# A change to a kernel

A Trainium2 kernel in Tile. Each change is traced through the code before it is run; then its result is given, and at the end why.

## The reference

~~~python
import math
import jax, jax.numpy as jnp
from jax import lax
import numpy as np
D_MODEL = 1024
BATCH = 1
SEQ = 2048
DEPTH = 1
DEC_BATCH = 1
DEC_SEQ = 32
PAST_LEN = 1024
CHUNK = 64
N_HEADS = 8
N_KV = 2
HEAD_DIM = 128
ATT_W = N_HEADS * HEAD_DIM
KV_W = N_KV * HEAD_DIM
ROT_FRAC = 4
ROPE_THETA = 500000.0
IDX_HEADS = 8
IDX_DIM = 64
TOPK_MAX = 256
CONV_W = 3
CONV_DIM = D_MODEL
Q_BLOCK = 128
EPS = 1e-6
SPLIT_SIZES = (ATT_W, KV_W, KV_W, ATT_W, IDX_HEADS * IDX_DIM, IDX_DIM, IDX_HEADS,
               CONV_DIM, CONV_DIM, CONV_DIM, CONV_DIM, D_MODEL, D_MODEL)
PROJ_W = 4 * ATT_W // 2 + 2 * KV_W + IDX_HEADS * IDX_DIM + IDX_DIM + IDX_HEADS + 4 * CONV_DIM + 2 * D_MODEL
kernel_name = "hybrid_streaming_dsa_shortconv_step"
def rms_norm(x, g):
    xf = x.astype(jnp.float32)
    y = xf * lax.rsqrt(jnp.mean(xf * xf, axis=-1, keepdims=True) + EPS)
    return (y * g.astype(jnp.float32)).astype(x.dtype)
def partial_rope(x, pos):
    dh = x.shape[-1]
    rot = dh // ROT_FRAC
    half = rot // 2
    inv = ROPE_THETA ** (-2.0 * jnp.arange(half, dtype=jnp.float32) / rot)
    ang = pos.astype(jnp.float32)[:, None] * inv[None, :]
    cos = jnp.cos(ang)[:, None, :]
    sin = jnp.sin(ang)[:, None, :]
    xr = x[..., :rot].astype(jnp.float32)
    x1, x2 = xr[..., :half], xr[..., half:]
    out = jnp.concatenate([x1 * cos - x2 * sin, x2 * cos + x1 * sin], axis=-1)
    return jnp.concatenate([out.astype(x.dtype), x[..., rot:]], axis=-1)
def sparse_attention(q, qi, wi, q_pos, k, v, ki, k_pos, topk):
    B, Q = q.shape[0], q.shape[1]
    logits = jnp.einsum('bqhd,bsd->bqhs', qi, ki).astype(jnp.float32) * (IDX_DIM ** -0.5)
    score = jnp.einsum('bqh,bqhs->bqs', wi.astype(jnp.float32) * (IDX_HEADS ** -0.5),
                       jax.nn.relu(logits))
    admissible = (k_pos[None, :] // CHUNK) <= (q_pos[:, None] // CHUNK)
    score = jnp.where(admissible[None], score, -jnp.inf)
    _, idx = lax.top_k(score, topk)
    valid = admissible[jnp.arange(Q)[None, :, None], idx]
    bidx = jnp.arange(B)[:, None, None]
    kg = k[bidx, idx]
    vg = v[bidx, idx]
    qg = q.reshape(B, Q, N_KV, N_HEADS // N_KV, HEAD_DIM)
    s = jnp.einsum('bqhgd,bqkhd->bqhgk', qg, kg).astype(jnp.float32) * (HEAD_DIM ** -0.5)
    s = jnp.where(valid[:, :, None, None, :], s, -jnp.inf)
    p = jax.nn.softmax(s, axis=-1).astype(v.dtype)
    o = jnp.einsum('bqhgk,bqkhd->bqhgd', p, vg)
    return o.reshape(B, Q, ATT_W)
def encoder_layer(x, c, pos, past_k, past_v, past_ki, conv_state,
                  w_ada, b_ada, norm_g, w_in, q_norm_g, k_norm_g, conv_w, w_pa, w_pb, w_out):
    B, T, _ = x.shape
    P = past_k.shape[1]
    mod = jax.nn.silu(c) @ w_ada + b_ada
    shift, scale, gate = jnp.split(mod, 3, axis=-1)
    h = rms_norm(x, norm_g) * (1.0 + scale[:, None, :]) + shift[:, None, :]
    proj = h @ w_in
    (q, k, v, za, qi, ki, wi, u, bg, cg, zb, ga, gb) = jnp.split(
        proj, list(np.cumsum(SPLIT_SIZES)[:-1]), axis=-1)
    q = partial_rope(rms_norm(q.reshape(B, T, N_HEADS, HEAD_DIM), q_norm_g), pos)
    k = partial_rope(rms_norm(k.reshape(B, T, N_KV, HEAD_DIM), k_norm_g), pos)
    v = v.reshape(B, T, N_KV, HEAD_DIM)
    qi = partial_rope(qi.reshape(B, T, IDX_HEADS, IDX_DIM), pos)
    ki = partial_rope(ki[:, :, None, :], pos)[:, :, 0, :]
    k_all = jnp.concatenate([past_k, k], axis=1)
    v_all = jnp.concatenate([past_v, v], axis=1)
    ki_all = jnp.concatenate([past_ki, ki], axis=1)
    L = P + T
    k_pos = jnp.arange(L, dtype=jnp.int32)
    topk = min(TOPK_MAX, L // 4)
    qb = min(Q_BLOCK, T)
    nb = T // qb
    def to_blocks(a):
        return jnp.moveaxis(a.reshape((B, nb, qb) + a.shape[2:]), 1, 0)
    o = lax.map(lambda args: sparse_attention(args[0], args[1], args[2], args[3],
                                              k_all, v_all, ki_all, k_pos, topk),
                (to_blocks(q), to_blocks(qi), to_blocks(wi), pos.reshape(nb, qb)))
    o = jnp.moveaxis(o, 0, 1).reshape(B, T, ATT_W)
    a_out = (o * jax.nn.silu(za)) @ w_pa
    cv = cg * u
    cp = jnp.concatenate([conv_state, cv], axis=1)
    y_conv = conv_w[0] * cp[:, 0:T]
    for j in range(1, CONV_W):
        y_conv = y_conv + conv_w[j] * cp[:, j:j + T]
    b_out = (bg * y_conv * jax.nn.silu(zb)) @ w_pb
    new_conv = cp[:, -(CONV_W - 1):]
    merged = jax.nn.sigmoid(ga) * a_out + jax.nn.sigmoid(gb) * b_out
    y = x + gate[:, None, :] * (merged @ w_out)
    return y, k, v, ki, new_conv
def setup_inputs(seed: int = 0) -> dict:
    key = jax.random.key(seed)
    ks = jax.random.split(key, 20)
    f = jnp.float32
    nrm = lambda k, shape, s: jax.random.normal(k, shape, f) * s
    return {
        "x_prompt": nrm(ks[0], (BATCH, SEQ, D_MODEL), 1.0),
        "x_sample": nrm(ks[1], (DEC_BATCH, DEC_SEQ, D_MODEL), 1.0),
        "cache_k": nrm(ks[2], (DEC_BATCH, PAST_LEN, N_KV, HEAD_DIM), 1.0),
        "cache_v": nrm(ks[3], (DEC_BATCH, PAST_LEN, N_KV, HEAD_DIM), 1.0),
        "cache_idx_k": nrm(ks[4], (DEC_BATCH, PAST_LEN, IDX_DIM), 1.0),
        "state_conv": nrm(ks[5], (DEC_BATCH, CONV_W - 1, CONV_DIM), 1.0),
        "c_prompt": nrm(ks[6], (BATCH, D_MODEL), 1.0),
        "c_sample": nrm(ks[7], (DEC_BATCH, D_MODEL), 1.0),
        "w_ada": nrm(ks[8], (D_MODEL, 3 * D_MODEL), 0.5 * D_MODEL ** -0.5),
        "b_ada": nrm(ks[9], (3 * D_MODEL,), 0.01),
        "norm_g": 1.0 + nrm(ks[10], (D_MODEL,), 0.02),
        "w_in": nrm(ks[11], (D_MODEL, PROJ_W), D_MODEL ** -0.5),
        "q_norm_g": 1.0 + nrm(ks[12], (HEAD_DIM,), 0.02),
        "k_norm_g": 1.0 + nrm(ks[13], (HEAD_DIM,), 0.02),
        "conv_w": nrm(ks[14], (CONV_W, CONV_DIM), CONV_W ** -0.5),
        "w_pa": nrm(ks[15], (ATT_W, D_MODEL), ATT_W ** -0.5),
        "w_pb": nrm(ks[16], (CONV_DIM, D_MODEL), CONV_DIM ** -0.5),
        "w_out": nrm(ks[17], (D_MODEL, D_MODEL), D_MODEL ** -0.5),
    }
def reference(x_prompt, x_sample, cache_k, cache_v, cache_idx_k, state_conv, c_prompt, c_sample,
              w_ada, b_ada, norm_g, w_in, q_norm_g, k_norm_g, conv_w, w_pa, w_pb, w_out):
    dt = x_prompt.dtype
    yp = x_prompt
    for _ in range(DEPTH):
        yp, k_p, v_p, ki_p, conv_p = encoder_layer(
            yp, c_prompt, jnp.arange(SEQ, dtype=jnp.int32),
            jnp.zeros((BATCH, 0, N_KV, HEAD_DIM), dt), jnp.zeros((BATCH, 0, N_KV, HEAD_DIM), dt),
            jnp.zeros((BATCH, 0, IDX_DIM), dt), jnp.zeros((BATCH, CONV_W - 1, CONV_DIM), dt),
            w_ada, b_ada, norm_g, w_in, q_norm_g, k_norm_g, conv_w, w_pa, w_pb, w_out)
    ys = x_sample
    for _ in range(DEPTH):
        ys, k_s, v_s, ki_s, conv_s = encoder_layer(
            ys, c_sample, PAST_LEN + jnp.arange(DEC_SEQ, dtype=jnp.int32),
            cache_k, cache_v, cache_idx_k, state_conv,
            w_ada, b_ada, norm_g, w_in, q_norm_g, k_norm_g, conv_w, w_pa, w_pb, w_out)
    return (yp, ys, k_p, v_p, ki_p, conv_p, k_s, v_s, ki_s, conv_s)
_drawn_inputs = setup_inputs
def setup_inputs(seed=0):
    import zlib
    import numpy as np
    out = dict(_drawn_inputs(seed))
    spreads = {}
    factors = {'cache_k': 7.457,
     'cache_v': 5.783,
     'cache_idx_k': 6.604,
     'state_conv': 2.8,
     'b_ada': 2.865,
     'q_norm_g': 8.0,
     'k_norm_g': 2.766}
    for name, (base, spread) in spreads.items():
        noise = np.random.default_rng([zlib.crc32(name.encode()), seed]).standard_normal(out[name].shape)
        drawn = base * np.exp(spread * noise) if base else spread * noise
        out[name] = __import__('jax').numpy.asarray(drawn.astype(out[name].dtype))
    for name, factor in factors.items():
        out[name] = (out[name] * factor).astype(out[name].dtype)
    return out
~~~

## The kernel

This version passes the check below. Parts that the changes do not touch are left out, as marked.

~~~python
import math
from contextlib import ExitStack
import numpy as np
import concourse.bass as bass
import concourse.tile as tile
from concourse import mybir
from concourse._compat import with_exitstack
F32 = mybir.dt.float32
F32R = mybir.dt.float32r
BF16 = mybir.dt.bfloat16
I32 = mybir.dt.int32
AF = mybir.ActivationFunctionType
ALU = mybir.AluOpType
AX = mybir.AxisListType
PSUM = bass.MemoryType.PSUM
DRAM = bass.MemoryType.DRAM
P = 128
D = 1024
KT = 8
SEQ = 2048
NS = 32
PAST = 1024
LS = PAST + NS
NTOK = SEQ + NS
NB = 16
EPS = 1e-6
SCALE = 128 ** -0.5
NEG = -1e30
INADM = -3.0e38
TAKEN = -3.3e38
HUGE = 3.0e38
# ... lines 32 to 37 stand in the diff
    def __init__(self, **kw):
        self.__dict__.update(kw)
def cuts(n, unit=P, most=4):
    k = n // unit
    parts = []
    m = -(-k // most)
    for i in range(m):
        parts.append((k // m + (1 if i < k % m else 0)) * unit)
    out, o = [], 0
    for w in parts:
        out.append((o, w))
        o += w
    return out
# ... lines 51 to 65 left out
def body(ctx, tc, x_prompt, x_sample, cache_k, cache_v, cache_idx_k, state_conv, c_prompt, c_sample,
# ... lines 67 to 69 left out
    V, S, G, T = nc.vector, nc.scalar, nc.gpsimd, nc.tensor
    load = nc.sync.dma_start
    store = nc.sync.dma_start
    uid = [0]
    def nm(s):
        uid[0] += 1
        return f"{s}_{uid[0]}"
    cp = ctx.enter_context(tc.tile_pool(name="cp", bufs=1))
    dp = ctx.enter_context(tc.tile_pool(name="dp", bufs=1, space=DRAM))
    q_d = dp.tile([NTOK, 1024], F32, name="q_d", tag="q_d")
    k_d = dp.tile([NTOK, 256], F32, name="k_d", tag="k_d")
    v_d = dp.tile([NTOK, 256], F32, name="v_d", tag="v_d")
# ... lines 82 to 84 left out
    z_d = dp.tile([KT, P, NTOK], F32, name="z_d", tag="z_d")
    a_d = dp.tile([KT, P, NTOK], F32, name="a_d", tag="a_d")
# ... lines 87 to 89 left out
    m_d = [dp.tile([P, P * (b + 1)], BF16, name=f"m_d{b}", tag=f"m_d{b}") for b in range(NB)]
    ms_d = dp.tile([NS, LS], BF16, name="ms_d", tag="ms_d")
    ident = cp.tile([P, P], F32, name="ident")
# ... lines 93 to 100 left out
    ones = cp.tile([P, P], F32, name="ones")
# ... lines 102 to 110 left out
    amod = cp.tile([P, KT, 2], F32, name="amod")
    bmod = cp.tile([P, KT, 2], F32, name="bmod")
# ... lines 113 to 122 left out
    def x_rows(t):
        return x_prompt[0, t * P:(t + 1) * P] if t < NB else x_sample[0]
    def rsqrt_mean(dst, ss, n, width, tmp):
        G.tensor_scalar(tmp, ss, 1.0 / n, EPS, ALU.mult, ALU.add)
        G.tensor_tensor(dst, tmp, half[:tmp.shape[0], :width], ALU.pow)
    def split(hi, lo, src, eng=None):
        S.copy(hi, src)
        (eng or V).tensor_tensor(lo, src, hi.bitcast(F32), ALU.subtract)
# ... lines 131 to 135 left out
        pt = env.pst.tile([P, 512], F32, name=nm("pt"), tag="pt")
# ... lines 137 to 141 left out
    def index_steps(env, b, full):
        smp = b == NB
        n = NS if smp else P
        L = LS if smp else P * (b + 1)
        keys = env.kiS if smp else env.kiT
        parts = [(0, 352), (352, 352), (704, 352)] if smp else cuts(L)
        ip, pst, psi, small = env.ip, env.pst, env.psi, env.small
        st = {}
        steps = []
        def prep(g):
            qd = ip.tile([P, 4, 2, 64], F32, name=nm("qd"), tag="qd", bufs=2)
            src = qi_d[b * P:b * P + n, 256 * g:256 * g + 256].rearrange("t (h d) -> t h d", h=4)
            load(qd[:n, :, 0, :], src)
            load(qd[:n, :, 1, :], src)
            qh = st["qh"] = ip.tile([P, 4, P], F32R, name=nm("qh"), tag="qh", bufs=2)
            ql = st["ql"] = ip.tile([P, 4, P], F32R, name=nm("ql"), tag="ql", bufs=2)
            pt = pst.tile([P, 4, P], F32, name=nm("pt"), tag="pt")
            for h in range(4):
                T.transpose(pt[:, h, :n], qd[:n, h].rearrange("p a d -> p (a d)"), ident[:n, :n])
            split(qh[:, :, :n], ql[:, :, :n], pt[:, :, :n])
            if g == 0:
                st["sc"] = ip.tile([P, SEQ], F32, name=nm("sc"), tag="sc", bufs=2)
        def score(h, o, w):
            qh, ql, sc = st["qh"], st["ql"], st["sc"]
            pi = psi.tile([P, 512], F32, name=nm("pi"), tag="pi")
# ... lines 167 to 179 left out
        def close():
            if not smp:
                V.memset(st["sc"][0:64, L - 64:L], INADM)
# ... lines 183 to 188 left out
            mb = ip.tile([P, SEQ], F32, name=nm("low"), tag="low").bitcast(BF16)
            V.tensor_scalar(mb[:n, :L], st["sc"][:n, :L], TAKEN, NEG, ALU.is_gt, ALU.mult)
# ... lines 191 to 198 left out
        p_ = 257.0 / l0
# ... lines 200 to 204 left out
            ga = st["low"] = ip.tile([P, SEQ], F32, name=nm("low"), tag="low")
# ... lines 206 to 219 left out
            V.tensor_scalar(st["low"][:n, :L], st["sc"][:n, :L], t, None, ALU.is_ge, ALU.add, accum_out=dst)
# ... lines 221 to 230 left out
        def pick():
            w, sc, low = st["w"], st["sc"], st["low"]
# ... lines 233 to 266 left out
            V.tensor_scalar(low[:n, :L], low[:n, :L], kk, None, ALU.is_le)
            V.scalar_tensor_tensor(low[:n, :L], sc[:n, :L], v, low[:n, :L], ALU.is_equal, ALU.mult)
            V.scalar_tensor_tensor(low[:n, :L], sc[:n, :L], v, low[:n, :L], ALU.is_gt, ALU.add)
            mb = sc[:, :SEQ].bitcast(BF16)
            V.tensor_scalar(mb[:n, :L], low[:n, :L], 1.0, -NEG, ALU.subtract, ALU.mult)
            store(ms_d if smp else m_d[b], mb[:n, :L])
        def late(f):
            with tc.high_priority(-LATE):
                f()
        steps.append((0.1, lambda: late(bracket)))
        for i in range(ROUNDS):
# ... lines 278 to 283 stand in the diff
        hp = p1.enter_context(tc.tile_pool(name="hp", bufs=1))
        wp = p1.enter_context(tc.tile_pool(name="wp", bufs=2))
        fp = p1.enter_context(tc.tile_pool(name="fp", bufs=1))
# ... lines 287 to 299 stand in the diff
            row = small()
            V.tensor_copy(row[:2, :256], pa[:2, :256])
            for f in range(2):
                o = (i * 2 + f) * 2
                T.transpose(pm[:, o:o + 2], row[:2, f * P:(f + 1) * P], ident[:2, :2])
        def ada_bias(pm, f0, f1):
            V.tensor_tensor(mod[:, f0:f1, :], pm[:, 2 * f0:2 * f1].rearrange("p (f v) -> p f v", v=2),
                            vecs[:, f0:f1].unsqueeze(2).to_broadcast([P, f1 - f0, 2]), ALU.add)
        def start():
            pt = pst.tile([P, 512], F32, name=nm("pt"), tag="pt")
            T.transpose(pt[:, :88], raw, ident[:88, :88])
            V.tensor_copy(vecs, pt[:, :88])
            ct = small()[:, :16]
            S.activation(ct, vecs[:, 56:72], AF.Tanh, scale=0.5)
# ... lines 314 to 321 stand in the diff
            V.memset(tail, 0.0)
            V.tensor_copy(tail[:, :, 2:4].rearrange("p k j -> p j k"), vecs[:, 72:88].rearrange("p (j k) -> p j k", j=2))
# ... lines 324 to 330 stand in the diff
            pt = pst.tile([P, 512], F32, name=nm("pt"), tag="pt")
            T.transpose(pt[:16, :P], gt, ident)
            gs = small()
            V.tensor_copy(gs[:16, :P], pt[:16, :P])
            store(gate_d.rearrange("v (f p) -> (v f) p", p=P), gs[:16, :P])
        def tables():
            load(rowc, rows_in.rearrange("(o d) -> o d", o=1).broadcast_to([P, 32]))
            load(ropet[:, 0:NB, :], rope[0:SEQ, :].rearrange("(t p) c -> p t c", p=P))
            load(ropet[:NS, 16, :], rope[SEQ:, :])
            load(gq, q_norm_g.rearrange("(o d) -> o d", o=1).broadcast_to([P, P]))
# ... lines 341 to 372 stand in the diff
        for ct in range(KT):
            for nme, c0 in (("za", CZA), ("ga", CGA), ("gb", CGB), ("cg", CCG), ("u", CU), ("bg", CBG), ("zb", CZB)):
                FEAT.append((nme, ct, c0 + ct * P))
        wseq = ([c for _, c in TOK] + [[(c0, P)] for _, _, c0 in FEAT]) * 2
        wraw, wspl = {}, {}
        def w_load(i):
            if i in wraw or i >= len(wseq):
                return
            r, o = [], 0
            for (c0, w) in wseq[i]:
                for a in range(0, w, P):
                    b_ = min(P, w - a)
                    rt = wp.tile([P, KT, P], F32, name=nm("wr"), tag="wr", bufs=3)
                    load(rt[:, :, :b_], w_in[:, c0 + a:c0 + a + b_].rearrange("(kt p) c -> p kt c", p=P))
                    r.append((rt, o, b_))
                    o += b_
            wraw[i] = r
# ... lines 390 to 414 left out
        def norm_stage1(pm, n):
            sq = small()
# ... lines 417 to 436 left out
                    pm = psm.tile([P, 512], F32, name=nm("pm"), tag="pm")
# ... lines 438 to 487 left out
        def feat_steps(hb, w0):
# ... lines 489 to 493 left out
            def emit(i, j):
# ... lines 495 to 497 left out
                pm = psm.tile([P, 512], F32, name=nm("pm"), tag="pm")
# ... lines 499 to 508 left out
                        cv = st["cv"] = fp.tile([P, 1060], F32, name=nm("cv"), tag="cv")
# ... lines 510 to 514 left out
                elif nme == "u":
                    cv = st["cv"]
# ... lines 517 to 534 left out
                elif nme == "zb":
                    y = st["y"]
                    th = small()
# ... lines 538 to 542 left out
                else:
                    if j == 0:
                        st["gt", i] = fp.tile([P, 1056], F32, name=nm("gt"), tag="gt", bufs=2)
# ... lines 546 to 549 left out
                    if last:
                        dst = {"za": z_d, "ga": ga_d, "gb": gb_d}[nme]
                        store(dst[ct, :, tb:tb + ntk], g[:, :ntk])
            nf = len(FEAT)
            todo = [(i, j) for i in range(nf - 2) for j in range(len(chunks))]
            todo += [(i, j) for j in range(len(chunks)) for i in (nf - 2, nf - 1)]
            for i, j in todo:
                steps.append((1.0, lambda i=i, j=j: emit(i, j)))
            return steps
        def early_masks():
            for b in range(2):
                mb = ip.tile([P, SEQ], F32, name=nm("low"), tag="low").bitcast(BF16)
# ... lines 562 to 580 stand in the diff
                side.append((4, gate_rows))
                side.append((1, early_masks))
            else:
                ck = ip.tile([P, 8, 64], F32, name="ck", tag="qd", bufs=2)
# ... lines 585 to 606 stand in the diff
            vlo = kp.tile([P, NB, 256], F32R, name="vlo")
            def kv_tile(ksrc, vsrc, j, n):
                kt_ = ap_.tile([P, 512], F32, name=nm("kv"), tag="kv")
                load(kt_[:n, 0:256], ksrc)
                load(kt_[:n, 256:512], vsrc)
                split(vhi[:n, j, :], vlo[:n, j, :], kt_[:n, 256:512])
                pt = pst.tile([P, 512], F32, name=nm("pt"), tag="pt")
                for g in range(2):
# ... lines 615 to 654 stand in the diff
                            for k, (o, w) in enumerate(grp):
                                T.matmul(ps[:, k, :w], st["qh"][:, col:col + P], khi[:, g, o:o + w], start=True, stop=False)
                                T.matmul(ps[:, k, :w], st["qh"][:, col:col + P], klo[:, g, o:o + w], start=False, stop=False)
                                T.matmul(ps[:, k, :w], st["ql"][:, col:col + P], khi[:, g, o:o + w], start=False, stop=True)
                            o, w = grp[0]
                            if len(grp) == 2 and grp[1][1] == w:
                                ops = [(ps[:, :, :w], o, 2, w)]
# ... lines 662 to 704 stand in the diff
                    dg = ap_.tile([P, 2, 256], F32R, name=nm("dg"), tag="dg")
                    for k in range(2):
                        G.tensor_tensor(dg[:, k, :].rearrange("p (i q) -> p i q", i=2), ident.unsqueeze(1).to_broadcast([P, 2, P]),
# ... lines 708 to 746 stand in the diff
            gp = p3.enter_context(tc.tile_pool(name="gp", bufs=1))
            ep = p3.enter_context(tc.tile_pool(name="ep", bufs=2))
            psm = p3.enter_context(tc.tile_pool(name="psm3", bufs=6, space=PSUM))
            gate = gp.tile([P, 2, D], F32, name="gate")
            for v in range(2):
                load(gate[:, v, :], gate_d[v:v + 1, :].broadcast_to([P, D]))
            def w_get(src, c0, w):
                rt = wp.tile([P, KT, 256], F32, name=nm("wr"), tag="wr")
                load(rt[:, :, :w], src[:, c0:c0 + w].rearrange("(kt p) c -> p kt c", p=P))
                hi = wp.tile([P, KT, 256], F32R, name=nm("wh"), tag="wh")
                lo = wp.tile([P, KT, 256], F32R, name=nm("wl"), tag="wl")
# ... lines 758 to 760 left out
            for (t0, gn) in groups:
# ... lines 762 to 773 left out
                for c in range(KT):
# ... lines 775 to 779 left out
                    for nme, w_ in (("a", w_pa), ("b", w_pb)):
# ... lines 781 to 783 left out
                        for (o, w) in halves:
                            ps = psm.tile([P, 512], F32, name=nm("ps"), tag="ps")
# ... lines 786 to 792 left out
                tl = [(i * P, P) for i in range(4)] + ([(512, NS)] if gn > 512 else [])
                for cc in range(4):
                    whi, wlo = w_get(w_out, cc * 256, 256)
                    for (o, n) in tl:
                        smp = o == 512
                        xsrc = x_sample[0] if smp else x_prompt[0, t0 + o:t0 + o + n]
                        ydst = y_s[0] if smp else y_p[0, t0 + o:t0 + o + n]
                        xt = ep.tile([P, 256], F32, name=nm("x"), tag="x", bufs=4)
                        load(xt[:n], xsrc[:, cc * 256:(cc + 1) * 256])
                        ps = psm.tile([P, 512], F32, name=nm("ps"), tag="ps")
                        for kt in range(KT):
                            T.matmul(ps[:n, :256], mh[:, kt, o:o + n], whi[:, kt, :], start=(kt == 0), stop=False)
                            T.matmul(ps[:n, :256], mh[:, kt, o:o + n], wlo[:, kt, :], start=False, stop=False)
                            T.matmul(ps[:n, :256], ml[:, kt, o:o + n], whi[:, kt, :], start=False, stop=(kt == KT - 1))
                        yt = ep.tile([P, 256], F32, name=nm("yt"), tag="yt", bufs=4)
                        V.tensor_tensor(yt[:n], ps[:n, :256], gate[:n, 1 if smp else 0, cc * 256:(cc + 1) * 256], ALU.mult)
                        V.tensor_tensor(yt[:n], yt[:n], xt[:n], ALU.add)
                        store(ydst[:, cc * 256:(cc + 1) * 256], yt[:n])
    def general():
        with ExitStack() as pg:
            ip = pg.enter_context(tc.tile_pool(name="gip", bufs=1))
            psi = pg.enter_context(tc.tile_pool(name="gpsi", bufs=2, space=PSUM))
# ... lines 815 to 821 stand in the diff
                kt_ = ip.tile([P, 64], F32, name=nm("gk"), tag="gk", bufs=2)
                if t <= NB:
                    load(kt_[:n], ki_d[t * P:t * P + n, :])
                    idx_key(env, kiT if t < NB else kiS, t * P if t < NB else PAST, kt_[:n], n)
                else:
                    j = t - NB - 1
                    load(kt_, cache_idx_k[0, j * P:(j + 1) * P, :])
                    idx_key(env, kiS, j * P, kt_, P)
# ... lines 830 to 838 stand in the diff
    with tc.tile_pool(name="flp", bufs=1, space=PSUM) as flp:
        pf = flp.tile([P, 512], F32, name="pf")
        T.matmul(pf[:1, 0:1], flag, ones[:, 0:1], start=True, stop=True)
        V.tensor_copy(fi, pf[:1, 0:1])
    rv = nc.values_load(fi[0:1, 0:1], min_val=0, max_val=20 * P)
    with tc.If(rv > 0):
        general()
_INS = ["x_prompt", "x_sample", "cache_k", "cache_v", "cache_idx_k", "state_conv", "c_prompt", "c_sample",
        "w_ada", "b_ada", "norm_g", "w_in", "q_norm_g", "k_norm_g", "conv_w", "w_pa", "w_pb", "w_out"]
_OUTS = [(1, SEQ, D), (1, NS, D), (1, SEQ, 2, P), (1, SEQ, 2, P), (1, SEQ, 64), (1, 2, D),
         (1, NS, 2, P), (1, NS, 2, P), (1, NS, 64), (1, 2, D)]
def _consts():
# ... lines 851 to 858 left out
    rows = np.zeros(32, np.float32)
# ... lines 860 to 862 left out
def kernel(**inputs):
# ... lines 864 to 869 left out
    for name, a in src.items():
        a = np.ascontiguousarray(a)
        arrays[f"in_{name}_dram"] = a
        args.append(nc.dram_tensor(f"in_{name}_dram", a.shape, mybir.dt.from_np(a.dtype), kind="ExternalInput").ap())
    for i, shape in enumerate(_OUTS):
        args.append(nc.dram_tensor(f"out_{i}_dram", shape, F32, kind="ExternalOutput").ap())
# ... lines 876 to 879 left out
~~~

## The check

Each version is built for the chip and then run in the instruction-level simulator with its race detector on. The run must end, and the outputs must be finite and agree with the reference within bounds. A version can fail by a data race, a semaphore race, a deadlock, NaN or inf, wrong values, a read of memory that it has not written, or a refusal by the build. The simulator fills memory that was never written with NaN and refuses most reads of bytes that still belong to an earlier tile. Tile gives a tile its slot at its first write; tiles of one tag take their slots in the order in which the code first writes them, while other ready work may be reordered; a deadlock over slots is found when the kernel is built.

## Change 1, to the kernel above

~~~diff
--- before.py
+++ after.py
@@ -32,6 +32,7 @@
 ROUNDS = 11
 LATE = 4000
 ACT_EVERY = 2
+AHEAD = 2
 CQ, CK, CV, CZA, CQI, CKI, CWI = 0, 1024, 1280, 1536, 2560, 3072, 3136
 CU, CBG, CCG, CZB, CGA, CGB = 3144, 4168, 5192, 6216, 7240, 8264
 class Env:
@@ -278,6 +279,91 @@
             steps.append((L / 1000.0, lambda i=i: late(lambda: bisect(i))))
         steps.append((9 * L / 1000.0, lambda: late(pick)))
         return steps
+    def sample_steps(env):
+        steps = []
+        def group(g):
+            st = {}
+            parts = [(0, 512), (512, 512), (1024, 32)]
+            a_s = a_d[4 * g:4 * g + 4, :, SEQ:].rearrange("h p t -> p h t")
+            def rows(src_c, src_n, c):
+                t = env.small()
+                if c < 2:
+                    load(t.rearrange("p (j d) -> p j d", j=4), src_c[0, 512 * c:512 * c + 512, g, :].rearrange("(j p) d -> p j d", p=P))
+                else:
+                    load(t[:NS, 0:P], src_n[SEQ:, g * P:(g + 1) * P])
+                return t
+            def prep():
+                box = env.ip.tile([P, SEQ], F32, name=nm("box"), tag="sc", bufs=2)
+                st["s"], st["q"], st["m"] = box[:, 0:LS], box[:, LS:LS + P], box[:, LS + P:LS + P + LS // 2].bitcast(BF16)
+                for h in range(4):
+                    load(st["m"][h * NS:(h + 1) * NS, :], ms_d)
+                q = env.small()
+                load(q[:NS], q_d[SEQ:, 512 * g:512 * g + 512])
+                pt = env.pst.tile([P, 512], F32, name=nm("pt"), tag="pt")
+                for h in range(4):
+                    T.transpose(pt[:, h * NS:(h + 1) * NS], q[:NS, h * P:(h + 1) * P], ident[:NS, :NS])
+                S.copy(st["q"], pt[:, :P])
+                st["w"] = env.ip.tile([P, 64], F32, name=nm("w"), tag="w", bufs=2)
+            def logits(c):
+                o, n = parts[c]
+                kr = rows(cache_k, k_d, c)
+                pt = env.pst.tile([P, 512], F32, name=nm("pt"), tag="pt")
+                for j in range(-(-n // P)):
+                    m = min(P, n - j * P)
+                    T.transpose(pt[:, j * P:j * P + m], kr[:m, j * P:(j + 1) * P], ident[:m, :m])
+                kt_ = env.small()
+                S.copy(kt_[:, :n], pt[:, :n])
+                ps = env.psi.tile([P, 512], F32, name=nm("ps"), tag="pi")
+                T.matmul(ps[:, :n], st["q"], kt_[:, :n], start=True, stop=True)
+                w = st["w"]
+                V.tensor_tensor_reduce(st["s"][:, o:o + n], ps[:, :n], st["m"][:, o:o + n], 1.0, -3.0e38 if c == 0 else w[:, c - 1:c], ALU.add, ALU.max, w[:, c:c + 1])
+            def softmax():
+                w = st["w"]
+                V.tensor_scalar(w[:, 3:4], w[:, 2:3], -SCALE, None, ALU.mult)
+                S.activation(st["s"], st["s"], AF.Exp, bias=w[:, 3:4], scale=SCALE, accum_out=w[:, 4:5])
+                V.reciprocal(w[:, 5:6], w[:, 4:5])
+                st["po"] = env.psm.tile([P, 512], F32, name=nm("po"), tag="pm")
+            def weigh(c):
+                o, n = parts[c]
+                vr = rows(cache_v, v_d, c)
+                pt = env.pst.tile([P, 512], F32, name=nm("pt"), tag="pt")
+                nj = -(-n // P)
+                for j in range(nj):
+                    m = min(P, n - j * P)
+                    T.transpose(pt[:m, j * P:(j + 1) * P], st["s"][:, o + j * P:o + j * P + m], ident)
+                m = min(P, n)
+                p_ = env.small()
+                S.copy(p_[:m, :nj * P], pt[:m, :nj * P])
+                for j in range(nj):
+                    m = min(P, n - j * P)
+                    T.matmul(st["po"][:, 0:P], vr[:m, j * P:(j + 1) * P], p_[:m, j * P:(j + 1) * P], start=(c == 0 and j == 0), stop=(c == 2))
+            def close():
+                po = st["po"]
+                dg = env.small()
+                V.tensor_scalar(dg[:, 0:P], ident, st["w"][:, 5:6], None, ALU.mult)
+                T.matmul(po[:, P:2 * P], ones, dg[:, 0:P], start=True, stop=True)
+                a = env.small()
+                S.copy(a[:, 0:P], po[:, 0:P])
+                V.tensor_tensor(a[:, 0:P], a[:, 0:P], po[:, P:2 * P], ALU.mult)
+                store(a_s, a[:, 0:P].rearrange("p (h q) -> p h q", h=4))
+            def gate():
+                z = env.small()
+                load(z[:, 0:P].rearrange("p (h q) -> p h q", h=4), z_d[4 * g:4 * g + 4, :, SEQ:].rearrange("h p t -> p h t"))
+                load(z[:, P:2 * P].rearrange("p (h q) -> p h q", h=4), a_s)
+                G.tensor_tensor(z[:, 0:P], z[:, 0:P], z[:, P:2 * P], ALU.mult)
+                store(a_s, z[:, 0:P].rearrange("p (h q) -> p h q", h=4))
+            steps.append((1.0, prep))
+            for c in range(3):
+                steps.append((1.5, lambda c=c: logits(c)))
+            steps.append((1.0, softmax))
+            for c in range(3):
+                steps.append((1.5, lambda c=c: weigh(c)))
+            steps.append((1.0, close))
+            gates.append(gate)
+        gates = []
+        group(0)
+        group(1)
+        return steps, gates
     pix = ExitStack()
     ip = pix.enter_context(tc.tile_pool(name="ip", bufs=1))
     with ExitStack() as p1:
@@ -287,13 +373,18 @@
         psm = p1.enter_context(tc.tile_pool(name="psm", bufs=4, space=PSUM))
         psi = p1.enter_context(tc.tile_pool(name="psi", bufs=2, space=PSUM))
         pst = p1.enter_context(tc.tile_pool(name="pst", bufs=2, space=PSUM))
-        hhi = hp.tile([P, KT, 1056], F32R, name="hhi")
-        hlo = hp.tile([P, KT, 1056], F32R, name="hlo")
+        adas = [hp.tile([P, KT * 1056], F32, name=f"ada{i}", tag=("hhi", "hlo")[i]) for i in range(2)]
+        def ada_buf(i):
+            if i < 8:
+                return adas[i // 4][:, (i % 4) * 2048:(i % 4) * 2048 + 2048].rearrange("p (k c) -> p k c", k=KT)
+            return ip.tile([P, KT, 256], F32, name=nm("wada"), tag=("sc", "sc", "low")[i % 3], bufs=(2, 2, 1)[i % 3])
+        def ada_load(i):
+            w = ada_buf(i)
+            load(w, w_ada[:, i * 256:(i + 1) * 256].rearrange("(kt p) c -> p kt c", p=P))
+            return w
         kiT = hp.tile([P, SEQ], F32R, name="kiT")
         kiS = hp.tile([P, LS], F32R, name="kiS")
-        def ada(i, pm):
-            w = ip.tile([P, KT, 256], F32, name=nm("wada"), tag=("sc", "sc", "low")[i % 3], bufs=(2, 2, 1)[i % 3])
-            load(w, w_ada[:, i * 256:(i + 1) * 256].rearrange("(kt p) c -> p kt c", p=P))
+        def ada(i, pm, w):
             pa = psm.tile([P, 512], F32, name=nm("pa"), tag="pm")
             for kt in range(KT):
                 T.matmul(pa[:2, :256], cs[:, kt, :], w[:, kt, :], start=(kt == 0), stop=(kt == KT - 1))
@@ -314,8 +405,8 @@
             V.scalar_tensor_tensor(ct, ct, 1.0, vecs[:, 56:72], ALU.add, ALU.mult)
             V.tensor_scalar(cs.rearrange("p k v -> p v k"), ct.rearrange("p (v k) -> p v k", v=2), 0.5, None, ALU.mult)
             pm = psi.tile([P, 512], F32, name=nm("pm"), tag="pi")
-            for i in (0, 4, 1, 5, 2, 6, 3, 7):
-                ada(i, pm)
+            for i in ADA:
+                ada(i, pm, adaw[i])
             ada_bias(pm, 0, 16)
             V.tensor_copy(bmod, mod[:, 0:8, :])
             V.scalar_tensor_tensor(amod, mod[:, 8:16, :], 1.0, vecs[:, 24:32].unsqueeze(2).to_broadcast([P, 8, 2]), ALU.add, ALU.mult)
@@ -324,7 +415,7 @@
         def gate_rows():
             pm = psi.tile([P, 512], F32, name=nm("pm"), tag="pi")
             for i in range(8, 12):
-                ada(i, pm)
+                ada(i, pm, ada_load(i))
             ada_bias(pm, 16, 24)
             gt = small()[:, :16]
             V.tensor_scalar(gt.rearrange("p (v f) -> p f v", v=2), mod[:, 16:24, :], 0.25, None, ALU.mult)
@@ -341,32 +432,31 @@
             load(gk, k_norm_g.rearrange("(o d) -> o d", o=1).broadcast_to([P, P]))
         def small(w=512, rows=P):
             return fp.tile([P, 512], F32, name=nm("sm"), tag="sm", bufs=5)
-        def mk_h(tiles):
-            pairs = [tiles[i:i + 2] for i in range(0, len(tiles), 2)]
-            for pi, pr in enumerate(pairs):
-                xs = []
-                for xi, (t, n, off) in enumerate(pr):
-                    xtag = ("gt", "gt", "y", "cv")[2 * (pi % 2) + xi]
-                    xt = fp.tile([P, D], F32, name=nm("x"), tag=xtag, bufs=1 if xtag == "cv" else 2)
-                    load(xt[:n, :D], x_rows(t))
-                    sq = fp.tile([P, D], BF16, name=nm("sq"), tag="sq")
-                    st = fp.tile([P, 4], F32, name=nm("st"), tag="st", bufs=4)
-                    S.activation(sq[:n, :D], xt[:n, :D], AF.Square, accum_out=st[:n, 0:1])
-                    rsqrt_mean(st[:n, 2:3], st[:n, 0:1], float(D), 1, st[:n, 1:2])
-                    V.tensor_scalar(xt[:n, :D], xt[:n, :D], st[:n, 2:3], None, ALU.mult)
-                    xs.append(xt)
-                n0 = pr[0][1]
-                tot = sum(n for _, n, _ in pr)
-                off = pr[0][2]
-                vsel = 0 if pr[0][0] < NB else 1
-                for kt in range(KT):
-                    pt = (pst, psi)[kt % 2].tile([P, 512], F32, name=nm("pt"), tag=("pt", "pi")[kt % 2])
-                    for i, (t, n, _) in enumerate(pr):
-                        T.transpose(pt[:, i * P:i * P + n], xs[i][:n, kt * P:(kt + 1) * P], ident[:n, :n])
-                    f = small()
-                    V.tensor_scalar(f[:, :tot], pt[:, :tot], amod[:, kt, vsel:vsel + 1], bmod[:, kt, vsel:vsel + 1], ALU.mult, ALU.add)
-                    split(hhi[:, kt, off:off + tot], hlo[:, kt, off:off + tot], f[:, :tot], eng=(V, G)[kt % 2])
-        env = Env(ip=ip, fp=fp, pst=pst, psi=psi, small=small, kiT=kiT, kiS=kiS)
+        def x_rows_in(pi, pr):
+            xs = []
+            for xi, (t, n, off) in enumerate(pr):
+                xtag = ("gt", "gt", "y", "cv")[2 * (pi % 2) + xi]
+                xt = fp.tile([P, D], F32, name=nm("x"), tag=xtag, bufs=1 if xtag == "cv" else 2)
+                load(xt[:n, :D], x_rows(t))
+                sq = fp.tile([P, D], BF16, name=nm("sq"), tag="sq")
+                st = fp.tile([P, 4], F32, name=nm("st"), tag="st", bufs=4)
+                S.activation(sq[:n, :D], xt[:n, :D], AF.Square, accum_out=st[:n, 0:1])
+                rsqrt_mean(st[:n, 2:3], st[:n, 0:1], float(D), 1, st[:n, 1:2])
+                V.tensor_scalar(xt[:n, :D], xt[:n, :D], st[:n, 2:3], None, ALU.mult)
+                xs.append(xt)
+            return xs
+        def mk_h(pr, xs):
+            tot = sum(n for _, n, _ in pr)
+            off = pr[0][2]
+            vsel = 0 if pr[0][0] < NB else 1
+            for kt in range(KT):
+                pt = (pst, psi)[kt % 2].tile([P, 512], F32, name=nm("pt"), tag=("pt", "pi")[kt % 2])
+                for i, (t, n, _) in enumerate(pr):
+                    T.transpose(pt[:, i * P:i * P + n], xs[i][:n, kt * P:(kt + 1) * P], ident[:n, :n])
+                f = small()
+                V.tensor_scalar(f[:, :tot], pt[:, :tot], amod[:, kt, vsel:vsel + 1], bmod[:, kt, vsel:vsel + 1], ALU.mult, ALU.add)
+                split(hhi[:, kt, off:off + tot], hlo[:, kt, off:off + tot], f[:, :tot], eng=(V, G)[kt % 2])
+        env = Env(ip=ip, fp=fp, pst=pst, psi=psi, psm=psm, small=small, kiT=kiT, kiS=kiS)
         TOK = [("i0", [(CQI, 256), (CWI, 8)]), ("i1", [(CQI + 256, 320)]), ("k", [(CK, 256)]), ("v", [(CV, 256)])]
         TOK += [(f"q{i}", [(CQ + 256 * i, 256)]) for i in range(4)]
         FEAT = []
@@ -562,19 +652,34 @@
                 V.memset(mb[:, :P * (b + 1)], 0.0)
                 V.memset(mb[0:64, P * (b + 1) - 64:P * (b + 1)], NEG)
                 store(m_d[b], mb[:, :P * (b + 1)])
-        start()
         nw = len(TOK) + len(FEAT)
+        ADA = (0, 4, 1, 5, 2, 6, 3, 7)
+        adaw = {}
         for hb in range(2):
             tiles = [(hb * 8 + i, P, i * P) for i in range(8)]
             if hb:
                 tiles.append((NB, NS, 1024))
-            w_load(hb * nw)
-            mk_h(tiles[:2])
+            pairs = [tiles[i:i + 2] for i in range(0, len(tiles), 2)]
+            if hb == 0:
+                for i in ADA[:5]:
+                    adaw[i] = ada_load(i)
+                xs = x_rows_in(0, pairs[0])
+                for i in ADA[5:]:
+                    adaw[i] = ada_load(i)
+                w_load(0)
+                start()
+                hhi = hp.tile([P, KT, 1056], F32R, name="hhi", tag="hhi")
+                hlo = hp.tile([P, KT, 1056], F32R, name="hlo", tag="hlo")
+            else:
+                w_load(nw)
+                xs = x_rows_in(0, pairs[0])
+            mk_h(pairs[0], xs)
             w_split(hb * nw)
-            w_load(hb * nw + 1)
             if hb == 0:
                 tables()
-            mk_h(tiles[2:])
+            for pi in range(1, len(pairs)):
+                mk_h(pairs[pi], x_rows_in(pi, pairs[pi]))
+            w_load(hb * nw + 1)
             tok_phase(tiles, hb * nw)
             side = []
             if hb == 0:
@@ -585,22 +690,27 @@
                 load(ck, cache_idx_k[0].rearrange("(j p) d -> p j d", p=P))
                 for j in range(8):
                     side.append((0.2, lambda j=j: idx_key(env, kiS, j * P, ck[:, j, :], P)))
-            for b in (range(2, 8) if hb == 0 else range(8, 17)):
+            for b in ([2, 3, 4, 5, 6, 7] if hb == 0 else [16, 8, 9, 10, 11, 12, 13, 14, 15]):
                 side += index_steps(env, b, False)
+                if b == 10:
+                    steps, gates = sample_steps(env)
+                    side += steps
             weave(feat_steps(hb, hb * nw + len(TOK)), side)
+        for f in gates:
+            f()
         pt = pst.tile([P, 512], F32, name=nm("pt"), tag="pt")
         T.transpose(pt[:32, :P], cvlast, ident)
         cl = small()
         V.tensor_copy(cl[:32, :P], pt[:32, :P])
         store(conv_p[0].rearrange("j (k p) -> (j k) p", p=P), cl[0:16, :P])
         store(conv_s[0].rearrange("j (k p) -> (j k) p", p=P), cl[16:32, :P])
-    def attention():
+    def attention(ipx=None):
         with ExitStack() as p2:
             kp = p2.enter_context(tc.tile_pool(name="kp", bufs=1))
             ap_ = p2.enter_context(tc.tile_pool(name="ap", bufs=2))
             psq = p2.enter_context(tc.tile_pool(name="psq", bufs=2, space=PSUM))
-            pst = p2.enter_context(tc.tile_pool(name="pst2", bufs=2, space=PSUM))
-            pso = p2.enter_context(tc.tile_pool(name="pso", bufs=2, space=PSUM))
+            pst = p2.enter_context(tc.tile_pool(name="pst2", bufs=3, space=PSUM))
+            pso = p2.enter_context(tc.tile_pool(name="pso", bufs=1, space=PSUM))
             khi = kp.tile([P, 2, SEQ], F32R, name="khi")
             klo = kp.tile([P, 2, SEQ], F32R, name="klo")
             vhi = kp.tile([P, NB, 256], F32R, name="vhi")
@@ -615,40 +725,42 @@
                     T.transpose(pt[:, g * P:g * P + n], kt_[:n, g * P:(g + 1) * P], ident[:n, :n])
                 src = pt[:, 0:256].rearrange("p (g s) -> p g s", g=2)[:, :, :n]
                 split(khi[:, :, j * P:j * P + n], klo[:, :, j * P:j * P + n], src)
+            count = [0]
             def block(b):
-                smp = b == NB
-                n = NS if smp else P
-                L = LS if smp else P * (b + 1)
+                L = P * (b + 1)
                 r0 = b * P
                 st = {}
-                nj = 9 if smp else b + 1
-                parts = [(0, 352), (352, 352), (704, 352)] if smp else cuts(L)
+                nj = b + 1
+                parts = cuts(L)
                 groups = [parts[i:i + 2] for i in range(0, len(parts), 2)]
                 def prep():
                     q = ap_.tile([P, 1024], F32, name=nm("q"), tag="q", bufs=1)
-                    load(q[:n], q_d[r0:r0 + n, :])
+                    load(q, q_d[r0:r0 + P, :])
                     mk = st["mk"] = ap_.tile([P, SEQ], BF16, name=nm("mk"), tag="mk")
-                    if smp:
-                        for h in range(4):
-                            load(mk[h * NS:(h + 1) * NS, :L], ms_d)
-                    else:
-                        load(mk[:, :L], m_d[b])
+                    load(mk[:, :L], m_d[b])
                     qh = ap_.tile([P, 8 * P], F32R, name=nm("qh"), tag="qh")
                     ql = ap_.tile([P, 8 * P], F32R, name=nm("ql"), tag="ql")
                     for g in range(2):
                         pt = pst.tile([P, 512], F32, name=nm("pt"), tag="pt")
                         for h in range(4):
-                            T.transpose(pt[:, h * n:(h + 1) * n], q[:n, (4 * g + h) * P:(4 * g + h + 1) * P], ident[:n, :n])
-                        split(qh[:, g * 4 * n:(g + 1) * 4 * n], ql[:, g * 4 * n:(g + 1) * 4 * n], pt[:, :4 * n])
+                            T.transpose(pt[:, h * P:(h + 1) * P], q[:, (4 * g + h) * P:(4 * g + h + 1) * P], ident)
+                        split(qh[:, g * 512:(g + 1) * 512], ql[:, g * 512:(g + 1) * 512], pt)
                     st["qh"], st["ql"] = qh, ql
                 def qk(pr):
                     if pr == 0:
                         prep()
-                    sm = ap_.tile([P, 2, SEQ], F32, name=nm("s"), tag="s")
-                    sc = ap_.tile([P, 24], F32, name=nm("sc"), tag="sc", bufs=4)
+                    sc = ap_.tile([P, 24], F32, name=nm("sc"), tag="sc", bufs=5)
+                    g = pr // 2
+                    sms = []
+                    spare = count[0] % 3 == 2 and count[0] > 6 and ipx is not None
+                    count[0] += 1
                     for i in range(2):
+                        if spare:
+                            sm = ipx.tile([P, SEQ], F32, name=nm("s"), tag="sc", bufs=2)
+                        else:
+                            sm = ap_.tile([P, SEQ], F32, name=nm("s"), tag="s", bufs=4)
+                        sms.append(sm)
                         col = (2 * pr + i) * P
-                        g = i if smp else pr // 2
                         ci = 0
                         for grp in groups:
                             ps = psq.tile([P, 2, 512], F32, name=nm("ps"), tag="ps")
@@ -662,43 +774,35 @@
                             else:
                                 ops = [(ps[:, k:k + 1, :w], o, 1, w) for k, (o, w) in enumerate(grp)]
                             for src, o, nn, w in ops:
-                                out = sm[:, i, o:o + nn * w].rearrange("p (a b) -> p a b", a=nn)
+                                out = sm[:, o:o + nn * w].rearrange("p (a b) -> p a b", a=nn)
                                 mk = st["mk"][:, o:o + nn * w].rearrange("p (a b) -> p a b", a=nn)
                                 V.tensor_tensor_reduce(out, src, mk, 1.0, -3.0e38 if ci == 0 else sc[:, i * 8 + ci - 1:i * 8 + ci], ALU.add, ALU.max, sc[:, i * 8 + ci:i * 8 + ci + 1])
                                 ci += 1
                         c1 = i * 8 + ci - 1
                         V.tensor_scalar(sc[:, 16 + i:17 + i], sc[:, c1:c1 + 1], -SCALE, None, ALU.mult)
-                        S.activation(sm[:, i, :L], sm[:, i, :L], AF.Exp, bias=sc[:, 16 + i:17 + i], scale=SCALE, accum_out=sc[:, 18 + i:19 + i])
+                        S.activation(sm[:, :L], sm[:, :L], AF.Exp, bias=sc[:, 16 + i:17 + i], scale=SCALE, accum_out=sc[:, 18 + i:19 + i])
                     V.reciprocal(sc[:, 20:22], sc[:, 18:20])
-                    st[pr] = (sm, sc)
+                    st[pr] = (sms, sc)
                 def pv(pr):
-                    sm, sc = st.pop(pr)
+                    sms, sc = st.pop(pr)
                     po = pso.tile([P, 512], F32, name=nm("po"), tag="po")
-                    po2 = pso.tile([P, 512], F32, name=nm("po"), tag="po") if smp else None
+                    g = pr // 2
                     for j0 in range(0, nj, 2):
                         js = list(range(j0, min(j0 + 2, nj)))
-                        m = P if not smp else min(P, L - j0 * P)
                         pt = pst.tile([P, 512], F32, name=nm("pt"), tag="pt")
                         for jj, j in enumerate(js):
-                            m = min(P, L - j * P)
                             for i in range(2):
-                                T.transpose(pt[:m, (2 * jj + i) * P:(2 * jj + i + 1) * P], sm[:, i, j * P:j * P + m], ident)
+                                T.transpose(pt[:, (2 * jj + i) * P:(2 * jj + i + 1) * P], sms[i][:, j * P:(j + 1) * P], ident)
                         w = 256 * len(js)
-                        m = min(P, L - j0 * P)
                         th = ap_.tile([P, 512], F32R, name=nm("th"), tag="th", bufs=3)
                         tl = ap_.tile([P, 512], F32R, name=nm("tl"), tag="tl", bufs=3)
-                        split(th[:m, :w], tl[:m, :w], pt[:m, :w])
+                        split(th[:, :w], tl[:, :w], pt[:, :w])
                         for jj, j in enumerate(js):
-                            first, last = j == 0, j == nj - 1
-                            if smp:
-                                prs = [((po, po2)[i][:, 0:P], i, slice(2 * jj * P + i * P, 2 * jj * P + (i + 1) * P)) for i in range(2)]
-                            else:
-                                prs = [(po[:, 0:256], pr // 2, slice(2 * jj * P, 2 * jj * P + 256))]
-                            for (oc, g, pc) in prs:
-                                vh_, vl_ = vhi[:m, j, g * P:(g + 1) * P], vlo[:m, j, g * P:(g + 1) * P]
-                                T.matmul(oc, vh_, th[:m, pc], start=first, stop=False)
-                                T.matmul(oc, vh_, tl[:m, pc], start=False, stop=False)
-                                T.matmul(oc, vl_, th[:m, pc], start=False, stop=last)
+                            pc = slice(256 * jj, 256 * jj + 256)
+                            vh_, vl_ = vhi[:, j, g * P:(g + 1) * P], vlo[:, j, g * P:(g + 1) * P]
+                            T.matmul(po[:, 0:256], vh_, th[:, pc], start=(j == 0), stop=False)
+                            T.matmul(po[:, 0:256], vh_, tl[:, pc], start=False, stop=False)
+                            T.matmul(po[:, 0:256], vl_, th[:, pc], start=False, stop=(j == nj - 1))
                     rr = ap_.tile([P, 4], F32R, name=nm("rr"), tag="rr")
                     G.tensor_copy(rr[:, 0:2], sc[:, 20:22])
                     G.tensor_tensor(rr[:, 2:4], sc[:, 20:22], rr[:, 0:2].bitcast(F32), ALU.subtract)
@@ -708,39 +812,28 @@
                                         rr[:, 2 * k:2 * k + 2].bitcast(F32).unsqueeze(2).to_broadcast([P, 2, P]), ALU.mult)
                     T.matmul(po[:, 256:512], ones_r, dg[:, 0, :], start=True, stop=False)
                     T.matmul(po[:, 256:512], ones_r, dg[:, 1, :], start=False, stop=True)
-                    hs = slice(0, 8) if smp else slice(2 * pr, 2 * pr + 2)
+                    hs = slice(2 * pr, 2 * pr + 2)
                     z = ap_.tile([P, 256], F32, name=nm("z"), tag="z", bufs=3)
-                    load(z.rearrange("p (h q) -> p h q", h=8 if smp else 2), z_d[hs, :, r0:r0 + n].rearrange("h p t -> p h t"))
+                    load(z.rearrange("p (h q) -> p h q", h=2), z_d[hs, :, r0:r0 + P].rearrange("h p t -> p h t"))
                     a = ap_.tile([P, 256], F32, name=nm("a"), tag="a", bufs=3)
                     zr = ap_.tile([P, 256], F32, name=nm("zr"), tag="zr")
                     V.tensor_tensor(zr, z, po[:, 256:512], ALU.mult)
-                    if smp:
-                        for i, pp in enumerate((po, po2)):
-                            V.tensor_tensor(a[:, i * P:(i + 1) * P], zr[:, i * P:(i + 1) * P], pp[:, 0:P], ALU.mult)
-                    else:
-                        V.tensor_tensor(a, zr, po[:, 0:256], ALU.mult)
-                    store(a_d[hs, :, r0:r0 + n].rearrange("h p t -> p h t"), a.rearrange("p (h q) -> p h q", h=8 if smp else 2))
-                npair = 1 if smp else 4
-                return [(lambda pr=pr: qk(pr), lambda pr=pr: pv(pr)) for pr in range(npair)]
-            prev = None
-            for b in range(17):
-                if b == 16:
-                    if prev is not None:
-                        prev()
-                        prev = None
-                    ck = cache_k[0].rearrange("t h d -> t (h d)")
-                    cv_ = cache_v[0].rearrange("t h d -> t (h d)")
-                    for j in range(8):
-                        kv_tile(ck[j * P:(j + 1) * P, :], cv_[j * P:(j + 1) * P, :], j, P)
-                    kv_tile(k_d[SEQ:, :], v_d[SEQ:, :], 8, NS)
-                else:
-                    kv_tile(k_d[b * P:(b + 1) * P, :], v_d[b * P:(b + 1) * P, :], b, P)
+                    V.tensor_tensor(a, zr, po[:, 0:256], ALU.mult)
+                    store(a_d[hs, :, r0:r0 + P].rearrange("h p t -> p h t"), a.rearrange("p (h q) -> p h q", h=2))
+                return [(lambda pr=pr: qk(pr), lambda pr=pr: pv(pr)) for pr in range(4)]
+            have = 0
+            pend = []
+            for b in (4, 0, 5, 1, 6, 2, 7, 3, 8, 9, 10, 11, 12, 13, 14, 15):
+                while have <= b:
+                    kv_tile(k_d[have * P:(have + 1) * P, :], v_d[have * P:(have + 1) * P, :], have, P)
+                    have += 1
                 for qk, pv in block(b):
                     qk()
-                    if prev is not None:
-                        prev()
-                    prev = pv
-            prev()
+                    pend.append(pv)
+                    if len(pend) > AHEAD:
+                        pend.pop(0)()
+            for pv in pend:
+                pv()
     def outputs():
         with ExitStack() as p3:
             wp = p3.enter_context(tc.tile_pool(name="wp3", bufs=2))
@@ -815,7 +908,8 @@
             pst = pg.enter_context(tc.tile_pool(name="gpst", bufs=2, space=PSUM))
             kiT = ip.tile([P, SEQ], F32R, name="gkiT")
             kiS = ip.tile([P, LS], F32R, name="gkiS")
-            env = Env(ip=ip, fp=ip, pst=pst, psi=psi, kiT=kiT, kiS=kiS,
+            psm = pg.enter_context(tc.tile_pool(name="gpsm", bufs=2, space=PSUM))
+            env = Env(ip=ip, fp=ip, pst=pst, psi=psi, psm=psm, kiT=kiT, kiS=kiS,
                       small=lambda: ip.tile([P, 512], F32, name=nm("gs"), tag="gs", bufs=4))
             for t in range(25):
                 n = NS if t == NB else P
@@ -830,9 +924,12 @@
             for b in range(2, 17):
                 for _, f in index_steps(env, b, True):
                     f()
+            steps, gates = sample_steps(env)
+            for f in [f for _, f in steps] + gates:
+                f()
         attention()
         outputs()
-    attention()
+    attention(ip)
     pix.close()
     outputs()
     fi = cp.tile([1, 1], I32, name="fi")
~~~

### Trace

1. The diff, hunk by hunk.
- `AHEAD = 2`: depth of the `qk`/`pv` pipeline.
- `sample_steps`: sample attention in plain F32. Tags `sc`, `w`, `sm`, PSUM `pt`, `pi`, `pm`; DRAM `ms_d`, `q_d`, `k_d`, `v_d`, `z_d`, `a_d`.
- `adas`: two F32 tiles on tags `hhi`, `hlo` hold `w_ada` chunks 0 to 7.
- `start`, `gate_rows`: `ada` takes its weight tile as an argument.
- `mk_h` is split into `x_rows_in` and `mk_h`; `env` gains `psm`.
- Main loop: loads moved ahead of `start()`, `hhi`/`hlo` created later, block 16 indexed first, sample steps after block 10, `gates` after the weave.
- `attention`: `pst2` 3 banks, `pso` 1, sample branch removed, tag `s` 4 × [P, SEQ], spare tiles on `ipx` tag `sc`, new block order.
- `general`: pool `gpsm`, sample steps; `attention(ip)` on the main path.

2. `adas`. Each has 8 × 1056 = 8448 floats, the size of `hhi`. Chunk i uses columns `(i % 4) * 2048` onward: i=0 gives 0..2048 of `adas[0]`, i=7 gives 6144..8192 of `adas[1]`, inside 8448. All eight of `ADA` are loaded before `start()` reads `adaw[i]`. Can `hhi` starve on the one slot? Its first write is the `split` in `mk_h`, which needs `amod`, itself downstream of every reader of `adas`. The slot is free by then. `ADA`, `adaw`, `hhi` are bound in `body` before the closures run.

3. `x_rows_in` before `start()`. It reads x, `half` and its own `st`. The printed `start` does not write `half`; its initialisation lies in lines left out. Tags: pi=0 `gt`,`gt` (2 slots), pi=1 `y`,`cv`, pi=4 (hb=1) the lone tile 16 on `gt` with `vsel` 1. `w_load(0)` takes 128+128+8 columns, three `wr` slots of three; `w_load(1)` still follows `w_split(0)`.

4. Writers before the sample reads. `ms_d` is stored by `pick` of block 16, now first in `[16, 8, 9, ...]`, after the `idx_key` steps that fill `kiS`. `tok_phase` on tile 16 precedes the weave; its stores to `q_d`, `k_d`, `v_d` are in lines left out. `z_d` is stored in `emit` with `store(dst[ct, :, tb:tb + ntk], ...)`, up to ct=7 late in the weave. Is it read too early? In the sample code only `gate` reads it, and `for f in gates: f()` comes after `weave`. `gate` loads `a_s` after `close` stored it through the pool tile `a_d`, so the dependency is tracked.

5. `box` layout. `s` is 0..1056, `q` 1056..1184, `m` 1184..1712 floats, under 2048. The bitcast gives 1056 bf16 columns, matching `ms_d` [32, 1056] with no cast; four loads fill partitions 0, 32, 64, 96 onward. The `q` transposes put head h at columns 32h, so partition 32h+t of the logits meets mask row t.

6. `logits`. c=0, 1: `kr` holds key 512c + 128j + p at column block j; four transposes fill `pt[:, :512]`. c=2: n=32, `kr[:32, 0:128]` is written by `load(t[:NS, 0:P], ...)`, output `pt[:, 0:32]`, and the copy reads only `:n`. The reduce has one PSUM input, writes `w[:, c]`, and reads `w[:, c-1]` from the previous trip. `softmax` reads columns 2, 3, 4, each written just before. Both matmul operands are F32.

7. `weigh` and `close`, PSUM bits. `start=(c == 0 and j == 0)` opens the group in `po[:, 0:P]`; 4 + 4 + 1 matmuls follow in all, and `stop=(c == 2)` falls on the single j of c=2. There `pt[:32, :128]`, `p_[:32, :128]` and `vr[:32, 0:128]` are all written. Does `T.matmul(po[:, P:2 * P], ones, ..., start=True)` spoil the sum? The Trainium skill, PSUM — Partial Sum Buffer, says such a matmul clears the written-bits of the bank and leaves the data. Its warning concerns a group still open; this one has ended. The feature steps woven in between use other `pm` tiles, hence other banks. The last multiply has `a` in SBUF and one PSUM input. `gate` runs on GpSimd with SBUF operands only. `ones.T @ diag(1/sum)` puts each query's reciprocal in its column; the fill of `ones` is left out.

8. Slots in phase 1. `po` holds one of 4 `pm` slots across woven steps, leaving 3. Each sample step uses at most two `sm` tiles of five and drops them. Tag `sc` is written in the order 16, 8, 9, 10, box, box, 11, each finished before the second after it starts. Whether `index_steps` declares tag `w` with the same `bufs` is left out.

9. PSUM totals. Attention: `psq` 2 × 2 banks + 3 + 1 = 8 of 8, with `p1` closed, and `flp` closed before the `If`. `general`: 2 + 2 + 2 = 6, closed before `attention()`. With one `po` slot the `pv` calls run one after another; each releases after `V.tensor_tensor(a, zr, po[:, 0:256], ...)`. SBUF: tag `s` was 2 × 16 KiB and is 4 × 8 KiB.

10. `AHEAD` against tag `s`. Code order: qk0, qk1, qk2, pv0, qk3, pv1, qk4. `spare` first holds at count 8, and never in `general`. So qk0 and qk1 take all four slots and qk2 wants two more before pv0 is coded. Is this a cycle? pv0 needs `po`, `pt`, `th`, `tl`, `rr`, `dg`, `z`, `a`, `zr`; qk2 has no `prep` and writes only `ps`, `s`, `sc`. No tag is shared, pv0 is ready work that may move ahead, and it frees the two slots.

11. The block boundary, where `pt` is shared. Order: qk(4k−1), pv(4k−3), `kv_tile`, `prep`, qk(4k), pv(4k−2). The `pt` tiles of `kv_tile` and `prep` precede those of pv(4k−2). They need a `qh`/`mk` slot from the block two back, whose qk steps are done, and no `s` slot. qk(4k−1) needs only pv(4k−3), coded earlier. pv(4k−2) then frees slots for qk(4k). With spares at 8, 11, ..., 62, each spare pair is released by its pv before the next, three counts later. The final loop drains pv62 and pv63. `sc` has 3 live of 5.

12. Block order. b=4 loads kv tiles 0..4; b=0 needs tile 0; b=5 adds tile 5; b=15 brings `have` to 16. Every `khi[:, g, o:o + w]` below L is written first. The removed sample block takes along its overwrite of kv tiles 0..8; its `a_d` columns now come from `gate`, before `outputs`.

13. Weighing. No printed line gives a certain fault. The riskiest new access is qk2's write into tag `s` with all four slots held, closed by `pend.pop(0)()` releasing a `pv` that shares no tag with it. Lesser risks rest on unseen lines: the declaration of tag `w`, a build refusal, and the order kept by `weave`. The forecast is that the version passes.

Verdict before the run: it passes the check (chance of passing: 70 in 100).

### Result

The version passed the check.

## Why change 1 passed

A near version produced NaN or inf:

~~~text
NonfiniteError: z_d_66 has 4096 nan elements, 25%
~~~

From that version to this one:

~~~diff
--- before.py
+++ after.py
@@ -285,4 +285,5 @@
             st = {}
             parts = [(0, 512), (512, 512), (1024, 32)]
+            a_s = a_d[4 * g:4 * g + 4, :, SEQ:].rearrange("h p t -> p h t")
             def rows(src_c, src_n, c):
                 t = env.small()
@@ -342,9 +343,14 @@
                 V.tensor_scalar(dg[:, 0:P], ident, st["w"][:, 5:6], None, ALU.mult)
                 T.matmul(po[:, P:2 * P], ones, dg[:, 0:P], start=True, stop=True)
-                load(dg[:, P:2 * P].rearrange("p (h q) -> p h q", h=4), z_d[4 * g:4 * g + 4, :, SEQ:].rearrange("h p t -> p h t"))
                 a = env.small()
-                V.tensor_tensor(a[:, 0:P], dg[:, P:2 * P], po[:, P:2 * P], ALU.mult)
-                V.tensor_tensor(a[:, 0:P], a[:, 0:P], po[:, 0:P], ALU.mult)
-                store(a_d[4 * g:4 * g + 4, :, SEQ:].rearrange("h p t -> p h t"), a[:, 0:P].rearrange("p (h q) -> p h q", h=4))
+                S.copy(a[:, 0:P], po[:, 0:P])
+                V.tensor_tensor(a[:, 0:P], a[:, 0:P], po[:, P:2 * P], ALU.mult)
+                store(a_s, a[:, 0:P].rearrange("p (h q) -> p h q", h=4))
+            def gate():
+                z = env.small()
+                load(z[:, 0:P].rearrange("p (h q) -> p h q", h=4), z_d[4 * g:4 * g + 4, :, SEQ:].rearrange("h p t -> p h t"))
+                load(z[:, P:2 * P].rearrange("p (h q) -> p h q", h=4), a_s)
+                G.tensor_tensor(z[:, 0:P], z[:, 0:P], z[:, P:2 * P], ALU.mult)
+                store(a_s, z[:, 0:P].rearrange("p (h q) -> p h q", h=4))
             steps.append((1.0, prep))
             for c in range(3):
@@ -354,7 +360,9 @@
                 steps.append((1.5, lambda c=c: weigh(c)))
             steps.append((1.0, close))
+            gates.append(gate)
+        gates = []
         group(0)
         group(1)
-        return steps
+        return steps, gates
     pix = ExitStack()
     ip = pix.enter_context(tc.tile_pool(name="ip", bufs=1))
@@ -686,6 +694,9 @@
                 side += index_steps(env, b, False)
                 if b == 10:
-                    side += sample_steps(env)
+                    steps, gates = sample_steps(env)
+                    side += steps
             weave(feat_steps(hb, hb * nw + len(TOK)), side)
+        for f in gates:
+            f()
         pt = pst.tile([P, 512], F32, name=nm("pt"), tag="pt")
         T.transpose(pt[:32, :P], cvlast, ident)
@@ -914,5 +925,6 @@
                 for _, f in index_steps(env, b, True):
                     f()
-            for _, f in sample_steps(env):
+            steps, gates = sample_steps(env)
+            for f in [f for _, f in steps] + gates:
                 f()
         attention()
~~~

The weakest place was the read of `z_d` for the sample tokens. `emit` stores it with `store(dst[ct, :, tb:tb + ntk], g[:, :ntk])`, one `ct` at a time, spread through the second `weave`, while the sample steps enter `side` after block 10. The rule comes from the code's order and the check: a read coded before its store waits on no writer, and the simulator fills unwritten memory with NaN.

The near version loaded `z_d[4 * g:4 * g + 4, :, SEQ:]` inside `close`, in the middle of the weave. That slice holds 4 × 128 × 32 = 16384 elements. The message counts 4096 NaN, 25%, which is one plane of 128 × 32. The message does not name the plane; `FEAT` lists the `za` planes in `ct` order, so it is the last plane of a slice, `ct` = 3 in group 0 or `ct` = 7 in group 1. Group 0 is the likelier, since its `close` comes first and blocks 11 to 15 still follow in `side`. The body of `weave` is not printed, so this is inferred.

The passing version makes `close` store the normalised but ungated result to `a_s`. The `z_d` load now stands in `gate`, and `for f in gates: f()` is coded after `weave(...)`, hence after every `za` store. `gate` reloads `a_s` through the pool tile `a_d`, whose accesses Tile orders. In `general`, `gates` follows the steps and phase 1 has already filled `z_d`. Behaviour on the chip: not run.

The trace in hindsight. The forecast was right. Step 4 decided it: it saw that `z_d` is stored up to `ct` = 7 late in the weave and that `gate` runs after `weave`. "Coded earlier" in step 11 holds only against `kv_tile` and `prep`: pv(4k−3) is coded after qk(4k−1). Step 13 ranked the tag `s` slots riskiest, while the near version failed on `z_d`. The pass settles the slot questions of steps 10 and 11, the tag `w` declaration of step 8 and a build refusal. Steps 3 (`half`), 4 (`tok_phase` stores), 7 (`ones`), 8 (tag `w`) and 13 (order kept by `weave`) rested on left-out lines.

To carry over. When a consumer is moved into steps interleaved with its producers, list each DRAM scratch slice it loads and check that the store of the last plane of that slice is coded before the load.
